# A change to a kernel

A Trainium2 kernel in raw Bass. Each change is traced through the code before it is run; then its result is given, and at the end why.

## The inputs

From the reference program:

~~~python
D_MODEL = 1024
BATCH = 1
SEQ = 256
DEPTH = 2
EPS = 1e-6
MIX_W = 512
N_BRANCH = 4
A_HEADS = 4
A_V_DIM = MIX_W // A_HEADS
A_QK_DIM = A_V_DIM // 2
ATTN_Q_BLOCK = 128
B_HEADS = 4
B_HEAD_DIM = MIX_W // B_HEADS
MOBA_BLOCK = 256
MOBA_TOPK = 3
MOBA_Q_CHUNK = 16
C_WIDTH = MIX_W
C_GROUPS = 8
C_GROUP_DIM = C_WIDTH // C_GROUPS
C_CONV = 4
LRU_C = 8.0
D_HEADS = 4
D_HEAD_DIM = MIX_W // D_HEADS
D_CONV = 4
DELTA_CHUNK = 64
IN_SIZES = (MIX_W, MIX_W, MIX_W,
            MIX_W, MIX_W, MIX_W,
            C_WIDTH, C_WIDTH,
            MIX_W, MIX_W, MIX_W, MIX_W,
            D_HEADS, D_HEADS)
IN_COLS = sum(IN_SIZES)
FFN_DENSE = 2816
N_EXPERTS = 8
TOP_K = 2
FFN_EXPERT = 3584
N_DENSE = (DEPTH + 1) // 2
N_MOE = DEPTH // 2
kernel_name = "hybrid_gated_parallel_mixers_moe"
~~~

The reference program's inputs, by name, type and shape:

~~~text
x: float32 [1, 256, 1024]
norm_mix: float32 [2, 1024]
norm_ffn: float32 [2, 1024]
norm_final: float32 [1024]
w_in: float32 [2, 1024, 6152]
lam_q1: float32 [2, 64]
lam_k1: float32 [2, 64]
lam_q2: float32 [2, 64]
lam_k2: float32 [2, 64]
a_subln: float32 [2, 128]
c_conv_w: float32 [2, 4, 512]
c_conv_b: float32 [2, 512]
c_w_a: float32 [2, 8, 64, 64]
c_b_a: float32 [2, 8, 64]
c_w_x: float32 [2, 8, 64, 64]
c_b_x: float32 [2, 8, 64]
c_lambda: float32 [2, 512]
d_conv_w: float32 [2, 4, 1536]
d_A_log: float32 [2, 4]
d_dt_bias: float32 [2, 4]
d_norm: float32 [2, 128]
w_gate: float32 [2, 1024, 4, 1024]
b_gate: float32 [2, 4, 1024]
w_branch: float32 [2, 4, 512, 1024]
w_out: float32 [2, 1024, 1024]
ffn_w1: float32 [1, 1024, 2816]
ffn_w3: float32 [1, 1024, 2816]
ffn_w2: float32 [1, 2816, 1024]
router: float32 [1, 1024, 8]
moe_w1: float32 [1, 8, 1024, 3584]
moe_w3: float32 [1, 8, 1024, 3584]
moe_w2: float32 [1, 8, 3584, 1024]
~~~

## The kernel

This version passes the check below. Parts that the changes do not touch are left out, as marked.

~~~python
import math
from contextlib import ExitStack
import concourse.bass as bass
from concourse import mybir
F32 = mybir.dt.float32
F32R = mybir.dt.float32r
I32 = mybir.dt.int32
ALU = mybir.AluOpType
ACT = mybir.ActivationFunctionType
AX = mybir.AxisListType.X
P = 128
LAYERS, SEQ, DM = 2, 256, 1024
TT = SEQ // P
KD = DM // P
MIX = 512
# ... lines 16 to 19 left out
UC = 256
UNIT = KD * UC
MIX_SLOTS, FFN_SLOTS = 2, 6
NEG = -1.0e30
LRU_C = 8.0
EXPERTS, TOP_K = 8, 2
FFN, FFE = 2816, 3584
CHUNK = UC
DENSE_CHUNKS, MOE_CHUNKS = FFN // CHUNK, FFE // CHUNK
OVERFLOWS = (TOP_K * SEQ) // (P + 1)
PASSES = EXPERTS + OVERFLOWS
# ... lines 31 to 36 left out
C_IDENT, C_ONES, C_TRI, C_TRIX, C_CAUSAL, C_NEGT = 0, 128, 256, 384, 512, 768
# ... lines 38 to 41 left out
C_COLS = C_HALF + 32
# ... lines 43 to 52 left out
class Order:
    def __init__(self, eng, own):
        self.eng, self.own, self.count, self.open = eng, own, {}, []
    def run(self, ins, sem=None):
        sem = self.own if sem is None else sem
        ins.then_inc(sem, 1)
        self.count[sem.name] = self.count.get(sem.name, 0) + 1
        if sem not in self.open:
            self.open.append(sem)
    def settle(self):
        for sem in self.open:
            self.eng.wait_ge(sem, self.count[sem.name])
        self.open = []
    def step(self, ins, sem=None):
        self.run(ins, sem)
        self.settle()
def mixer_schedule():
# ... lines 70 to 93 left out
    out += chain + attn + [("stage", 0)]
    for j in range(BRANCHES * 4):
        out.append(("branch", j))
        if j % 4 == 0 and j < 12:
# ... lines 98 to 107 stand in the diff
    return last
def hybrid_trunk(nc, x, consts, params, cdiag, mix_units, dense_units, moe_units, norm_final, out):
    with ExitStack() as ctx:
        def sb(name, shape, dt=F32):
            return ctx.enter_context(nc.sbuf_tensor(name, shape, dt))
# ... lines 113 to 117 left out
        con = sb("con", [P, C_COLS])
        par = sb("par", [P, P_COLS])
        h = sb("h", [P, TT, DM])
        raw = [sb(f"raw{i}", [P, UNIT])[:, :] for i in range(MIX_SLOTS)]
        w_hi = [sb(f"w_hi{i}", [P, UNIT])[:, :].bitcast(F32R) for i in range(2)]
# ... lines 123 to 128 stand in the diff
        work_c = sb("work_c", [P, 6, NB, SEQ])
        work_d = sb("work_d", [P, 12 * (SEQ + 3)])
        work_e = sb("work_e", [P, 3, NB * SEQ])
        dcv = sb("dcv", [P, 12, SEQ])
        zt = sb("zt", [P, TT, MIX])
        dexp = sb("dexp", [P, TT, HEADS, P])
        sm = sb("sm", [P, 2, 2, SEQ])
        wT = sb("wT", [P, 2, SEQ])
        def in_gates(b0, b1):
            return gates[:, b0:b1, :].rearrange("p k t -> p (k t)")
        xs = in_gates(0, 8).rearrange("p (a d) -> p a d", a=TT)
# ... lines 140 to 142 left out
        cpad = in_gates(24, 29)[:, 0:NB * (SEQ + 3)].rearrange("p (b t) -> p b t", b=NB)
        dtmp, dusel = (in_gates(b, b + 4).rearrange("p (t h d) -> p t h d", t=TT, h=HEADS) for b in (24, 28))
        ot = zt[:, :, :].rearrange("p t (h d) -> p t h d", h=HEADS)
        banks_all = ctx.enter_context(nc.psum_tensor("banks_all", [P, 8, 512], F32))
        psum = [banks_all[:, i, :] for i in range(8)]
        ident = con[:, C_IDENT:C_IDENT + P]
        ones = con[:, C_ONES:C_ONES + P]
        tri = con[:, C_TRI:C_TRI + P]
        trix = con[:, C_TRIX:C_TRIX + P]
# ... lines 152 to 162 left out
        def heads_of(view):
            return view.rearrange("p (t h d) -> p t h d", t=TT, h=HEADS)
# ... lines 165 to 174 left out
        oT = [view.rearrange("p (b t) -> p b t", b=NB) if view is not None else oT_c[:, :, :]
              for view in (work_e[:, 0, :], work_e[:, 1, :], None, work_e[:, 2, :])]
        staged = [(x_hi[:, 0:NB, :], x_lo[:, 0:NB, :]),
                  tuple(v.rearrange("p (b t) -> p b t", b=NB) for v in (st_hi, st_lo))]
        ffn_raw = raw + [work_c[:, 2 * i:2 * i + 2, :, :].rearrange("p a b t -> p (a b t)") for i in range(3)]
        ffn_raw += [dcv[:, 0:8, :].rearrange("p b t -> p (b t)")]
# ... lines 181 to 186 stand in the diff
        xsel = in_gates(16, 20).rearrange("p (k s) -> p k s", k=KD)
        yexp = in_gates(20, 24)
        at = [0]
        def cols(n):
# ... lines 191 to 203 left out
        def cols2(n):
            at2[0] += n
            return work_d[:, at2[0] - n:at2[0]]
        lg, eq, one1, one2, pick, gsel, member, vslot = (cols2(16) for _ in range(8))
# ... lines 208 to 216 stand in the diff
            sp_arg sp_exp c_conv_ready c_gates_psum c_tanh c_a_t c_coef c_sqrt c_gelu_arg c_gelu_tanh
            ba_psum ba_cols ba_act dg_ready
            d_conv_ready d_tanh_ready d_silu_ready d_tok_psum d_tok_ready d_ss_ready d_rs_ready
            d_unit_ready d_back_psum d_T_ready d_cum_psum d_gcum_ready d_args_ready d_exp_ready d_ub_ready
            d_kk_psum d_u_ready d_xy_init dusel_ready inv_p_psum inv_p_ready inv_x_psum xy_ready
            r0_ready v0_psum v0_ready s_psum s_ready ks_psum ks_taken r1_ready v1_psum v1_ready
            o_psum o_ss_ready o_rs_ready z_tanh d_out_ready d_oT_psum
            at_s_psum at_s_taken at_max_ready at_exp_ready at_w_ready at_t_psum at_t_ready at_o_psum
# ... lines 225 to 230 stand in the diff
        for name in names.split():
            S[name] = sem(name)
        slot_loaded = [sem(f"slot_loaded{i}") for i in range(FFN_SLOTS)]
        def clear_semaphores():
            nums = sorted(s.num for s in sem_list)
            assert nums == list(range(nums[0], nums[-1] + 1))
            with nc.Block() as block:
                @block.sync
                def _(sp):
                    sp.sem_clear(range(nums[0], nums[-1] + 1))
        with nc.Block() as block:
            @block.sync
            def _(sp):
                sp.dma_start(con[:, :], consts).then_inc(S["in_loaded"], 16)
                sp.dma_start(h[:, :, :], x.rearrange("(t p) d -> p t d", p=P)).then_inc(S["in_loaded"], 16)
                sp.wait_ge(S["in_loaded"], 32)
        clear_semaphores()
        def norm_act(act, o):
            for t in range(TT):
                o.run(act.activation(in_gates(8, 12), h[:, t, :], ACT.Square,
                                     scale=DM ** -0.5, accum_out=ss[:, t:t + 1]), S["sumsq_ready"])
                o.settle()
        def pool_rsqrt(pool, o, n, scale, eps, ready):
# ... lines 254 to 279 left out
        def norm_split_act(act, o):
            for t in range(TT):
                for q in range(2):
                    act.wait_ge(S["xraw_ready"], 2 * t + q + 1)
                    cut = (slice(None), slice(4 * q, 4 * q + 4), slice(t * P, (t + 1) * P))
                    o.run(act.activation(x_hi[cut], xraw[cut], ACT.Copy), S["x_hi_ready"])
        def norm_split_dve(dve, o):
            for t in range(TT):
                for q in range(2):
                    dve.wait_ge(S["x_hi_ready"], 2 * t + q + 1)
                    dve.wait_ge(S["xraw_ready"], 2 * t + q + 1)
                    cut = (slice(None), slice(4 * q, 4 * q + 4), slice(t * P, (t + 1) * P))
                    o.run(dve.tensor_tensor(x_lo[cut], xraw[cut], x_hi[cut].bitcast(F32), ALU.subtract),
                          S["x_lo_ready"])
        def softplus_dve(dve, o, n, sem_arg, sem_exp, count):
# ... lines 295 to 297 left out
            dve.wait_ge(sem_exp, count)
# ... lines 299 to 313 left out
        def mixer_block(layer):
            with nc.Block() as block:
                @block.sync
                def _(sp):
# ... lines 318 to 321 left out
                    for u in range(MIX_UNITS):
                        if u >= MIX_SLOTS:
                            sp.wait_ge(S["unit_lo"], 2 * (u - MIX_SLOTS) + 2)
                        sp.dma_start(raw[u % MIX_SLOTS],
                                     mix_units[bass.ds(layer, 1), u, :, :].rearrange("l p c -> p (l c)")
                                     ).then_inc(slot_loaded[u % MIX_SLOTS], 16)
                @block.tensor
                def _(pe):
                    def unit(u, k):
                        return [w[u % 2].rearrange("p (k c) -> p k c", k=k) for w in (w_hi, w_lo)]
                    def proj(j):
# ... lines 333 to 339 left out
                        if U_Z <= u < U_A or u in (16, 17, 22, 23):
                            def operands(a, b, k):
                                return x[b][:, k, f * P:(f + 1) * P], w[a][:, k, :]
                        else:
                            def operands(a, b, k):
# ... lines 345 to 563 left out
                def _(act):
# ... lines 565 to 567 left out
                    def split_hi(half):
                        u, f = divmod(half, 2)
                        if u < MIX_UNITS:
                            if u >= 2:
                                act.wait_ge(S["unit_done"], u - 1)
                            act.wait_ge(slot_loaded[u % MIX_SLOTS], 16 * (u // MIX_SLOTS + 1))
                            cut = (slice(None), slice(f * UNIT // 2, (f + 1) * UNIT // 2))
                            copy(w_hi[u % 2][cut], raw[u % MIX_SLOTS][cut], S["unit_hi"])
# ... lines 576 to 587 left out
                    def proj(j):
# ... lines 589 to 614 left out
                        else:
                            for f in range(2):
                                b = 2 * (u - U_GATE) + f
                                ins = act.activation(gates[:, b, :], bank[:, f, :], ACT.Tanh,
# ... lines 619 to 653 left out
                    def d_tok(part):
                        if part == 0:
                            d_tanh(2)
                        for n in ((0, 1, 2, 3), (4, 5))[part]:
# ... lines 658 to 660 left out
                            copy((qtok, ktok, vtok)[g][:, t], hb(psum[3 + n % 5]), S["d_tok_ready"],
                                 scale=0.5 if g == 2 else 1.0)
# ... lines 663 to 774 left out
                def _(dve):
                    o = Order(dve, S["dve_own"])
                    TMPD = dtmp
                    def split_lo(half):
                        u, f = divmod(half, 2)
                        if u < MIX_UNITS:
                            dve.wait_ge(S["unit_hi"], half + 1)
                            cut = (slice(None), slice(f * UNIT // 2, (f + 1) * UNIT // 2))
                            o.run(dve.tensor_tensor(w_lo[u % 2][cut], raw[u % MIX_SLOTS][cut],
                                                    w_hi[u % 2][cut].bitcast(F32),
                                                    ALU.subtract), S["unit_lo"])
# ... lines 786 to 813 left out
                    def conv(dst, src, w, n0, n1, bias, ready):
                        for tap in range(TAPS):
                            for b in range(n0, n1):
                                col = w[:, b * TAPS + tap:b * TAPS + tap + 1]
                                if tap == 0 and bias is None:
                                    ins = dve.tensor_scalar(dst[:, b, :], src[:, b, 0:SEQ], col, None, ALU.mult)
                                elif tap == 0:
                                    ins = dve.tensor_scalar(dst[:, b, :], src[:, b, 0:SEQ], col, bias[:, b:b + 1],
                                                            ALU.mult, ALU.add)
                                else:
                                    ins = dve.scalar_tensor_tensor(dst[:, b, :], src[:, b, tap:tap + SEQ], col,
# ... lines 825 to 976 left out
                    def at_s(i):
# ... lines 978 to 988 left out
                        scale = (64 if b == 0 else P) ** -0.5
# ... lines 990 to 1013 left out
                    def at_oT(b):
# ... lines 1015 to 1026 left out
                        else:
                            o.settle()
                            dve.sem_inc(S["a_out_ready"], 1)
# ... lines 1030 to 1082 left out
        AHEAD = 2
        def over_chunks(eng, n, step):
            with eng.Fori(0, n // 2) as j:
                step(2 * j, 0, j)
                step(2 * j + 1, 1, j)
            if n % 2:
                step(n - 1, 0, n // 2)
        def load_chunk(sp, source, base, base_half):
            def step(c, half, j):
                sp.wait_ge(S["h13_psum"], base + c + 1)
                for i in range(2):
                    sp.dma_start(ffn_raw[3 * half + i], source(3 * c + i)).then_inc(slot_loaded[3 * half + i], 16)
                sp.wait_ge(S["w2_used"], base + c + 1)
                sp.dma_start(ffn_raw[3 * half + 2], source(3 * c + 2)).then_inc(slot_loaded[3 * half + 2], 16)
            return step
        def pe_chunks(pe, n, base, base_half, xT, width, product):
            def up(c, half, j):
                pe.wait_ge(S["f_hT_ready"], base + c + 1)
                for i in range(2):
                    pe.wait_ge(slot_loaded[3 * half + i], (base_half + j + 1) * 16)
                    w = ffn_raw[3 * half + i].rearrange("p (k c) -> p k c", k=KD)
                    for f in range(2):
                        for k in range(KD):
                            last = pe.matmul(psum[2 * half + i][:, f * width:(f + 1) * width],
                                             w[:, k, f * P:(f + 1) * P], xT[:, k, :], start=(k == 0),
                                             stop=(k == KD - 1))
                last.then_inc(S["h13_psum"], 1)
            def down(c, half, j, first=False, final=False):
                pe.wait_ge(S["f_hT_ready"], base + c + AHEAD + 1)
                pe.wait_ge(slot_loaded[3 * half + 2], (base_half + j + 1) * 16)
                w = ffn_raw[3 * half + 2].rearrange("p (f c) -> p f c", f=2)
                for f in range(2):
                    last = product(hT[half][:, f * width:(f + 1) * width], w[:, f, :], first and f == 0,
                                   final and f == 1)
                last.then_inc(S["w2_used"], 1)
            up(0, 0, 0)
            up(1, 1, 0)
            down(0, 0, 0, first=True)
            with pe.Fori(0, (n - 2) // 2) as j:
                up(2 * j + 2, 0, j + 1)
                down(2 * j + 1, 1, j)
                up(2 * j + 3, 1, j + 1)
                down(2 * j + 2, 0, j + 1)
            if n % 2:
                up(n - 1, 0, n // 2)
                down(n - 2, 1, n // 2 - 1)
                down(n - 1, 0, n // 2, final=True)
            else:
                down(n - 1, 1, n // 2 - 1, final=True)
        def act_chunk(act, base, width):
            def step(c, half, j):
                act.wait_ge(S["h13_psum"], base + c + AHEAD + 1)
                act.wait_ge(S["f_hT_ready"], base + c + 1)
                act.activation(fth[half][:, 0:2 * width], psum[2 * half][:, 0:2 * width], ACT.Tanh,
                               scale=0.5).then_inc(S["f_tanh"], 1)
            return step
        def dve_chunk(dve, base, width):
            def step(c, half, j):
                n = 2 * width
                dve.wait_ge(S["f_tanh"], base + c + 1)
                dve.scalar_tensor_tensor(fs[half][:, 0:n], fth[half][:, 0:n], 1.0, psum[2 * half][:, 0:n],
                                         ALU.add, ALU.mult).then_inc(S["f_h_ready"], 1)
                dve.wait_ge(S["w2_used"], base + c + 1)
                dve.wait_ge(S["f_h_ready"], base + c + 1)
                dve.tensor_tensor(hT[half][:, 0:n], fs[half][:, 0:n], psum[2 * half + 1][:, 0:n],
                                  ALU.mult).then_inc(S["f_hT_ready"], 1)
            return step
        def dense_block():
            with nc.Block() as block:
                @block.sync
                def _(sp):
                    over_chunks(sp, DENSE_CHUNKS, load_chunk(
                        sp, lambda u: dense_units[bass.ds(u, 1), :, :].rearrange("l p c -> p (l c)"), 0, 0))
                    sp.wait_ge(S["w2_used"], DENSE_CHUNKS + AHEAD)
                @block.tensor
                def _(pe):
                    pe.sem_inc(S["h13_psum"], AHEAD)
                    pe.sem_inc(S["w2_used"], AHEAD)
                    norm_pe(pe)
                    pe.wait_ge(S["xraw_ready"], 4)
                    def product(lhsT, w, first, final):
                        for t in range(TT):
                            for n in range(2):
                                last = pe.matmul(psum[4 + 2 * t + n][:, :], lhsT[:, t * P:(t + 1) * P],
                                                 w[:, n * 512:(n + 1) * 512], start=first, stop=final)
                        return last
                    pe_chunks(pe, DENSE_CHUNKS, 0, 0, xraw, SEQ, product)
                @block.scalar
                def _(act):
                    norm_act(act, Order(act, S["act_own"]))
                    over_chunks(act, DENSE_CHUNKS, act_chunk(act, 0, SEQ))
# ... lines 1174 to 1177 left out
                def _(dve):
                    o = Order(dve, S["dve_own"])
                    dve.sem_inc(S["f_hT_ready"], AHEAD)
                    norm_dve(dve, o, par_of("norm_ffn"))
                    over_chunks(dve, DENSE_CHUNKS, dve_chunk(dve, 0, SEQ))
                    dve.wait_ge(S["w2_used"], DENSE_CHUNKS + AHEAD)
                    for t in range(TT):
                        for n in range(2):
                            v = h[:, t, n * 512:(n + 1) * 512]
# ... lines 1187 to 1210 stand in the diff
                    for t in range(TT):
                        for k in range(KD):
                            last = pe.matmul(psum[0][:, 8 * t:8 * t + 8], xraw[:, k, t * P:(t + 1) * P], r[:, k, :],
                                             start=(k == 0), stop=(k == KD - 1))
                    last.then_inc(S["rt_psum"], 1)
                    pe.wait_ge(S["rt_member"], 1)
                    m = member.rearrange("p (t e) -> p t e", t=TT)
                    pe.matmul(psum[1][:, 0:8], trix, m[:, 0, :], start=True, stop=True)
                    pe.matmul(psum[1][:, 8:16], ones, m[:, 0, :], start=True, stop=False)
                    pe.matmul(psum[1][:, 8:16], trix, m[:, 1, :], start=False, stop=True)
# ... lines 1221 to 1284 stand in the diff
                    erev = con[:, C_EREV:C_EREV + EXPERTS]
                    def te(c):
                        return c.rearrange("p (t e) -> p t e", t=TT)
                    def each_t(row):
                        return row.unsqueeze(1).to_broadcast([P, TT, EXPERTS])
                    def each_e(c):
                        return c.unsqueeze(2).to_broadcast([P, TT, EXPERTS])
                    def best(src, value, chosen):
                        o.step(dve.tensor_reduce(value, te(src), AX, ALU.max))
                        o.step(dve.tensor_tensor(te(eq), te(src), each_e(value), ALU.is_equal))
                        o.step(dve.tensor_tensor(te(eq), te(eq), each_t(erev), ALU.mult))
                        o.step(dve.tensor_reduce(fi, te(eq), AX, ALU.max))
                        o.step(dve.tensor_tensor(te(chosen), each_t(erev), each_e(fi), ALU.is_equal))
# ... lines 1298 to 1303 left out
                    o.step(dve.tensor_tensor(dm, m1, m0, ALU.subtract), S["rt_arg"])
# ... lines 1305 to 1314 left out
                    o.step(dve.tensor_scalar(over, psum[1][:, 16:24], float(P), None, ALU.is_gt))
                    o.step(dve.memset(onesE, 1.0))
                    o.step(dve.tensor_tensor_scan(incl, onesE, over, 0.0, ALU.mult, ALU.add))
                    o.step(dve.tensor_tensor(pos, incl, over, ALU.subtract))
                    so = slot_of.rearrange("p (t q) -> p t q", t=TT)
                    go = gate_of.rearrange("p (t q) -> p t q", t=TT)
# ... lines 1321 to 1327 stand in the diff
                        o.step(dve.scalar_tensor_tensor(sq, pos, float(q), over, ALU.is_equal, ALU.mult))
                        o.step(dve.tensor_tensor(tmp8, sq, eidx, ALU.mult))
                        o.step(dve.tensor_reduce(table[:, EXPERTS + q:EXPERTS + q + 1], tmp8, AX, ALU.add))
                        for src, dst, shift in ((vslot, so, -float(P)), (gsel, go, 0.0)):
                            o.step(dve.tensor_tensor(te(pick), te(src), each_t(sq), ALU.mult))
                            o.step(dve.tensor_reduce(fi, te(pick), AX, ALU.add))
# ... lines 1334 to 1366 stand in the diff
            with nc.If(layer < 1):
                dense_block()
            with nc.Else():
                moe_block()
            clear_semaphores()
        with nc.Block() as block:
            gain_row = raw[0][:, 0:DM]
            @block.sync
            def _(sp):
                sp.dma_start(gain_row, norm_final).then_inc(S["in_loaded"], 16)
                for t in range(TT):
                    sp.wait_ge(S["xs_ready"], t + 1)
                    sp.dma_start(out[t * P:(t + 1) * P, :], xs[:, t, :]).then_inc(S["out_stored"], 16)
                sp.wait_ge(S["out_stored"], TT * 16)
# ... lines 1381 to 1477 left out
~~~

## The check

Each version is built for the chip and then run in the instruction-level simulator with its race detector on. The run must end, and the outputs must be finite and agree with the reference within bounds. A version can fail by a data race, a semaphore race, a deadlock, NaN or inf, wrong values, a read of memory that it has not written, or a refusal by the build. The simulator fills memory that was never written with NaN and refuses most reads of bytes that still belong to an earlier tile.

## Change 1, to the kernel above

~~~diff
--- before.py
+++ after.py
@@ -98,10 +98,10 @@
             out.append(("stage", j // 4 + 1))
     out += [("out", j) for j in range(DM // UC)]
     return out
-def product3(pe, out, operands, n, hi_ready=None, lo_ready=None, count=0):
+def product3(pe, out, operands, n, hi_ready=None, lo_ready=None, count=None):
     for i, (a, b) in enumerate(((0, 0), (0, 1), (1, 0))):
         for k in range(n):
-            if k % (n // 2) == 0 and b == 0 and count:
+            if k % (n // 2) == 0 and b == 0 and count is not None:
                 pe.wait_ge(lo_ready if a else hi_ready, count + k // (n // 2))
             lhsT, rhs = operands(a, b, k)
             last = pe.matmul(out, lhsT, rhs, start=(i == 0 and k == 0), stop=(i == 2 and k == n - 1))
@@ -123,6 +123,8 @@
         w_lo = [sb(f"w_lo{i}", [P, UNIT])[:, :].bitcast(F32R) for i in range(2)]
         x_hi, x_lo = (sb(n, [P, KD, SEQ])[:, :, :].bitcast(F32R) for n in ("x_hi", "x_lo"))
         st_hi, st_lo = (sb(n, [P, 4 * SEQ])[:, :].bitcast(F32R) for n in ("st_hi", "st_lo"))
+        ht_hi, ht_lo = ([v[:, i * CHUNK:(i + 1) * CHUNK].bitcast(F32R) for i in range(2)]
+                        for v in (sb("ht_hi", [P, 2 * CHUNK]), sb("ht_lo", [P, 2 * CHUNK])))
         small = sb("small", [P, 512])
         gates = sb("gates", [P, BRANCHES * KD, SEQ])
         oT_c = sb("oT_c", [P, NB, SEQ])
@@ -181,6 +183,10 @@
         hT = [dexp[:, :, :, :].rearrange("p t h d -> p (t h d)")[:, i * 512:(i + 1) * 512] for i in range(2)]
         fth = [in_gates(28, 32)[:, i * 512:(i + 1) * 512] for i in range(2)]
         fs = [in_gates(24, 28)[:, i * 512:(i + 1) * 512] for i in range(2)]
+        hf = [zt[:, i, 0:CHUNK] for i in range(2)]
+        w_parts = [(w_hi[0], w_lo[0]), (w_hi[1], w_lo[1]),
+                   tuple(v.rearrange("p k t -> p (k t)") for v in (x_hi, x_lo))]
+        xsel_hi, xsel_lo = (v.rearrange("p (k s) -> p k s", k=KD) for v in (st_hi, st_lo))
         sel = sm[:, 0, :, 0:P]
         selg = sm[:, 1, :, 0:P]
         selgT = wT[:, 0, :]
@@ -208,9 +214,9 @@
         m0, m1, dm, em, p0, p1, fi = (cols2(2) for _ in range(7))
         cnt, over, pos, incl, tmp8, onesE = (cols2(EXPERTS) for _ in range(6))
         selq = cols2(OVERFLOWS * EXPERTS)
-        slot_of, gate_of = cols2(TT * PASSES), cols2(TT * PASSES)
-        table = cols2(PASSES + 1)
-        table_i = sb("table_i", [P, PASSES + 1], I32)
+        slot_of, gate_of = cols2(TT * (PASSES + 1)), cols2(TT * (PASSES + 1))
+        table = cols2(PASSES + 2)
+        table_i = sb("table_i", [P, PASSES + 2], I32)
         names = """in_loaded small_loaded act_own dve_own pool_own
             sumsq_ready rstd_ready xs_ready xT_psum xraw_ready x_hi_ready x_lo_ready
             unit_hi unit_lo unit_done proj_evac st_hi_ready st_lo_ready acc_hi_ready acc_lo_ready
@@ -225,6 +231,8 @@
             at_o_taken a_ss_ready a_rs_ready a_out_ready at_oT_psum lam_arg lam_exp
             c_out_ready oA_ready oB_ready oD_ready br_psum br_taken acc_ready out_psum
             h13_psum f_tanh f_h_ready f_hT_ready y_psum w13_used w2_used f_out_taken
+            h1_psum h3_psum hT_psum f_s_ready f_hi_ready f_lo_ready
+            loads_over w1_hi w1_lo w3_hi w3_lo w2_hi w2_lo xsel_ready xsel_hi_ready xsel_lo_ready
             rt_psum rt_arg rt_exp rt_member rank_psum table_ready
             sel_ready gather_psum gather_ready selT_psum selT_ready y_ready scat_psum scat_taken out_stored"""
         S = {}
@@ -1187,24 +1195,42 @@
                             o.run(dve.scalar_tensor_tensor(v, psum[4 + 2 * t + n][:, :], 0.5, v, ALU.mult, ALU.add))
                     o.settle()
         def moe_block():
-            n_passes = PASSES
+            n = MOE_CHUNKS
+            kinds = ("w1", "w3", "w2")
+            def half_of(view, f):
+                return view[:, f * UNIT // 2:(f + 1) * UNIT // 2]
             with nc.Block() as block:
                 @block.sync
                 def _(sp):
+                    def load(row, i, slot):
+                        sp.dma_start(ffn_raw[2 * i + slot], moe_units[row, :, :].rearrange("l p c -> p (l c)")
+                                     ).then_inc(slot_loaded[2 * i + slot], 16)
+                    def load_chunk_of(expert, c, q, slot):
+                        for i, kind in enumerate(kinds):
+                            sp.wait_ge(S[kind + "_lo"], 2 * q - 2)
+                            load(bass.ds((expert * n + c) * 3 + i, 1), i, slot)
+                    for c in range(2):
+                        for i in range(3):
+                            load(slice(3 * c + i, 3 * c + i + 1), i, c)
                     sp.wait_ge(S["table_ready"], 1)
-                    total = sp.value_load(table_i[0:1, PASSES:PASSES + 1], min_val=EXPERTS, max_val=PASSES)
-                    with sp.Fori(0, n_passes) as p:
+                    total = sp.value_load(table_i[0:1, PASSES + 1:PASSES + 2], min_val=EXPERTS, max_val=PASSES)
+                    with sp.Fori(0, PASSES) as p:
                         expert = sp.value_load(table_i[0:1, bass.ds(p, 1)], min_val=0, max_val=EXPERTS - 1)
+                        after = sp.value_load(table_i[0:1, bass.ds(p + 1, 1)], min_val=0, max_val=EXPERTS - 1)
                         with sp.If(p < total):
-                            over_chunks(sp, MOE_CHUNKS, load_chunk(
-                                sp, lambda u: moe_units[bass.ds(expert * (3 * MOE_CHUNKS) + u, 1), :, :]
-                                .rearrange("l p c -> p (l c)"), p * MOE_CHUNKS, p * (MOE_CHUNKS // 2)))
+                            with sp.Fori(0, (n - 2) // 2) as j:
+                                for k in range(2):
+                                    load_chunk_of(expert, 2 * j + 2 + k, p * n + 2 * j + 2 + k, k)
+                            for k in range(2):
+                                load_chunk_of(after, k, p * n + n + k, k)
                         with sp.Else():
                             sp.nop()
+                    for slot in slot_loaded:
+                        sp.wait_ge(slot, total * (n // 2 * 16) + 16)
+                    sp.sem_inc(S["loads_over"], 1)
                 @block.tensor
                 def _(pe):
-                    pe.sem_inc(S["h13_psum"], AHEAD)
-                    pe.sem_inc(S["w2_used"], AHEAD)
+                    pe.sem_inc(S["w2_used"], 1)
                     norm_pe(pe)
                     pe.wait_ge(S["xraw_ready"], 4)
                     r = par_of("router").rearrange("p (k e) -> p k e", k=KD)
@@ -1221,64 +1247,159 @@
                     pe.matmul(psum[1][:, 16:24], ones, m[:, 0, :], start=True, stop=False)
                     pe.matmul(psum[1][:, 16:24], ones, m[:, 1, :], start=False, stop=True).then_inc(S["rank_psum"], 1)
                     pe.wait_ge(S["table_ready"], 1)
-                    total = pe.value_load(table_i[0:1, PASSES:PASSES + 1], min_val=EXPERTS, max_val=PASSES)
-                    with pe.Fori(0, n_passes) as p:
+                    total = pe.value_load(table_i[0:1, PASSES + 1:PASSES + 2], min_val=EXPERTS, max_val=PASSES)
+                    def gather(p):
+                        for k in range(KD):
+                            for t in range(TT):
+                                last = pe.matmul(psum[6 + k // 4][:, (k % 4) * P:(k % 4 + 1) * P],
+                                                 xs[:, t, k * P:(k + 1) * P], sel[:, t, :], start=(t == 0),
+                                                 stop=(t == TT - 1))
+                        last.then_inc(S["gather_psum"], 1)
+                    def scatter(t, p):
+                        pe.wait_ge(S["y_ready"], p * 2 + 2)
+                        pe.wait_ge(S["selT_ready"], p + 1)
+                        pe.wait_ge(S["scat_taken"], p * 4 + 2 * t + 2)
+                        for m in range(2):
+                            last = pe.matmul(psum[6 + m][:, :], selgT[:, t * P:(t + 1) * P],
+                                             yexp[:, m * 512:(m + 1) * 512], start=True, stop=True)
+                        last.then_inc(S["scat_psum"], 1)
+                    def up(i, par_, q):
+                        w = [v.rearrange("p (k c) -> p k c", k=KD) for v in w_parts[i]]
+                        x = (xsel_hi, xsel_lo)
+                        product3(pe, psum[par_][:, i * CHUNK:(i + 1) * CHUNK],
+                                 lambda a, b, k: (x[b][:, k, :], w[a][:, k, :]), KD,
+                                 S[kinds[i] + "_hi"], S[kinds[i] + "_lo"], q * 2 + 1
+                                 ).then_inc(S[("h1_psum", "h3_psum")[i]], 1)
+                    def turn(par_, q):
+                        pe.wait_ge(S["f_h_ready"], q + 1)
+                        for f in range(2):
+                            last = pe.transpose(psum[2 + par_][:, f * P:(f + 1) * P], hf[par_][:, f * P:(f + 1) * P],
+                                                ident)
+                        last.then_inc(S["hT_psum"], 1)
+                    def down(par_, q, first=False, final=False):
+                        w = [v.rearrange("p (f c) -> p f c", f=2) for v in w_parts[2]]
+                        x = (ht_hi[par_], ht_lo[par_])
+                        pe.wait_ge(S["f_lo_ready"], q + 1)
+                        for i, (a, b) in enumerate(((0, 0), (0, 1), (1, 0))):
+                            for f in range(2):
+                                if b == 0:
+                                    pe.wait_ge(S["w2_lo" if a else "w2_hi"], q * 2 + f + 1)
+                                for m in range(2):
+                                    last = pe.matmul(psum[4 + m][:, :], x[b][:, f * P:(f + 1) * P],
+                                                     w[a][:, f, m * 512:(m + 1) * 512],
+                                                     start=first and i == 0 and f == 0, stop=final and i == 2 and f == 1)
+                        last.then_inc(S["w2_used"], 1)
+                    def step(par_, q):
+                        up(0, par_, q)
+                        turn(1 - par_, q - 1)
+                        up(1, par_, q)
+                        down(1 - par_, q - 1)
+                    pe.wait_ge(S["sel_ready"], 1)
+                    gather(0)
+                    with pe.Fori(0, PASSES) as p:
                         with pe.If(p < total):
-                            pe.wait_ge(S["sel_ready"], p + 1)
-                            pe.wait_ge(S["scat_taken"], p * 4 + 4)
-                            for k in range(KD):
-                                for t in range(TT):
-                                    last = pe.matmul(psum[6 + k // 4][:, (k % 4) * P:(k % 4 + 1) * P],
-                                                     xs[:, t, k * P:(k + 1) * P], sel[:, t, :], start=(t == 0),
-                                                     stop=(t == TT - 1))
-                            last.then_inc(S["gather_psum"], 1)
+                            q0 = p * n
+                            pe.wait_ge(S["xsel_lo_ready"], p * 2 + 2)
+                            up(0, 0, q0)
+                            scatter(0, p)
+                            up(1, 0, q0)
+                            scatter(1, p)
+                            up(0, 1, q0 + 1)
+                            turn(0, q0)
+                            pe.wait_ge(S["scat_taken"], p * 4 + 6)
                             for t in range(TT):
-                                last = pe.transpose(psum[4][:, t * P:(t + 1) * P], selg[:, t, :], ident)
+                                last = pe.transpose(psum[6][:, t * P:(t + 1) * P], selg[:, t, :], ident)
                             last.then_inc(S["selT_psum"], 1)
-                            pe.wait_ge(S["gather_ready"], p * 2 + 2)
-                            pe.wait_ge(S["selT_ready"], p + 1)
-                            def product(lhsT, w, first, final):
-                                for n in range(2):
-                                    last = pe.matmul(psum[4 + n][:, :], lhsT, w[:, n * 512:(n + 1) * 512],
-                                                     start=first, stop=final)
-                                return last
-                            pe_chunks(pe, MOE_CHUNKS, p * MOE_CHUNKS, p * (MOE_CHUNKS // 2), xsel, P, product)
-                            pe.wait_ge(S["y_ready"], p * 2 + 2)
-                            for t in range(TT):
-                                if t == 1:
-                                    pe.wait_ge(S["scat_taken"], p * 4 + 6)
-                                for n in range(2):
-                                    last = pe.matmul(psum[6 + n][:, :], selgT[:, t * P:(t + 1) * P],
-                                                     yexp[:, n * 512:(n + 1) * 512], start=True, stop=True)
-                                last.then_inc(S["scat_psum"], 1)
+                            up(1, 1, q0 + 1)
+                            down(0, q0, first=True)
+                            with pe.Fori(0, (n - 2) // 2) as j:
+                                for k in range(2):
+                                    step(k, q0 + 2 * j + 2 + k)
+                            pe.wait_ge(S["sel_ready"], p + 2)
+                            pe.wait_ge(S["selT_ready"], p + 2)
+                            gather(p + 1)
+                            turn(1, q0 + n - 1)
+                            down(1, q0 + n - 1, final=True)
                         with pe.Else():
                             pe.nop()
+                    for t in range(TT):
+                        scatter(t, total)
                 @block.scalar
                 def _(act):
                     norm_act(act, Order(act, S["act_own"]))
+                    def split_hi(i, q, slot, loads):
+                        act.wait_ge(slot_loaded[2 * i + slot], loads * 16)
+                        for f in range(2):
+                            act.activation(half_of(w_parts[i][0], f), half_of(ffn_raw[2 * i + slot], f),
+                                           ACT.Copy).then_inc(S[kinds[i] + "_hi"], 1)
+                    for i in range(2):
+                        split_hi(i, 0, 0, 1)
+                    for m in range(2):
+                        act.activation(yexp[:, m * 512:(m + 1) * 512], con[:, 0:512], ACT.Copy,
+                                       scale=0.0).then_inc(S["y_ready"], 1)
+                    act.activation(selgT, con[:, 0:SEQ], ACT.Copy, scale=0.0).then_inc(S["selT_ready"], 1)
                     act.wait_ge(S["rt_arg"], 1)
                     act.activation(em, dm, ACT.Exp).then_inc(S["rt_exp"], 1)
                     act.wait_ge(S["table_ready"], 1)
-                    total = act.value_load(table_i[0:1, PASSES:PASSES + 1], min_val=EXPERTS, max_val=PASSES)
-                    with act.Fori(0, n_passes) as p:
+                    total = act.value_load(table_i[0:1, PASSES + 1:PASSES + 2], min_val=EXPERTS, max_val=PASSES)
+                    def xsel_split(p):
+                        for m in range(2):
+                            act.wait_ge(S["xsel_ready"], p * 2 + m + 1)
+                            act.activation(xsel_hi[:, 4 * m:4 * m + 4, :], xsel[:, 4 * m:4 * m + 4, :],
+                                           ACT.Copy).then_inc(S["xsel_hi_ready"], 1)
+                    def hidden_hi(par_, q):
+                        act.wait_ge(S["hT_psum"], q + 1)
+                        act.activation(ht_hi[par_], psum[2 + par_][:, 0:CHUNK], ACT.Copy).then_inc(S["f_hi_ready"], 1)
+                    def step(par_, q, pairs, first=False, p=None):
+                        act.wait_ge(S["h1_psum"], q + 1)
+                        act.activation(fth[par_][:, 0:CHUNK], psum[par_][:, 0:CHUNK], ACT.Tanh,
+                                       scale=0.5).then_inc(S["f_tanh"], 1)
+                        if not first:
+                            hidden_hi(1 - par_, q - 1)
+                        split_hi(0, q + 1, 1 - par_, pairs + 1 + par_)
+                        act.wait_ge(S["h3_psum"], q + 1)
+                        split_hi(1, q + 1, 1 - par_, pairs + 1 + par_)
+                        act.wait_ge(S["w2_used"], q + 1)
+                        split_hi(2, q, par_, pairs + 1)
+                    xsel_split(0)
+                    with act.Fori(0, PASSES) as p:
                         with act.If(p < total):
+                            q0, pairs = p * n, p * (n // 2)
+                            step(0, q0, pairs, first=True)
+                            step(1, q0 + 1, pairs)
                             act.wait_ge(S["selT_psum"], p + 1)
-                            act.activation(selgT, psum[4][:, 0:SEQ], ACT.Copy).then_inc(S["selT_ready"], 1)
-                            over_chunks(act, MOE_CHUNKS, act_chunk(act, p * MOE_CHUNKS, P))
-                            act.wait_ge(S["w2_used"], p * MOE_CHUNKS + MOE_CHUNKS + AHEAD)
-                            for n in range(2):
-                                act.activation(yexp[:, n * 512:(n + 1) * 512], psum[4 + n][:, :],
+                            act.activation(selgT, psum[6][:, 0:SEQ], ACT.Copy).then_inc(S["selT_ready"], 1)
+                            with act.Fori(0, (n - 2) // 2) as j:
+                                for k in range(2):
+                                    step(k, q0 + 2 * j + 2 + k, pairs + j + 1)
+                            hidden_hi(1, q0 + n - 1)
+                            xsel_split(p + 1)
+                            act.wait_ge(S["w2_used"], q0 + n + 1)
+                            for m in range(2):
+                                act.activation(yexp[:, m * 512:(m + 1) * 512], psum[4 + m][:, :],
                                                ACT.Copy).then_inc(S["y_ready"], 1)
                         with act.Else():
                             act.nop()
                 @block.gpsimd
                 def _(pool):
                     norm_pool(pool, Order(pool, S["pool_own"]))
+                    pool.wait_ge(S["table_ready"], 1)
+                    total = pool.value_load(table_i[0:1, PASSES + 1:PASSES + 2], min_val=EXPERTS, max_val=PASSES)
+                    with pool.Fori(0, PASSES) as p:
+                        with pool.If(p < total):
+                            with pool.Fori(0, n // 2) as j:
+                                for k in range(2):
+                                    for f in range(2):
+                                        pool.wait_ge(S["w2_hi"], (p * n + 2 * j + k) * 2 + f + 1)
+                                        pool.tensor_tensor(half_of(w_parts[2][1], f), half_of(ffn_raw[4 + k], f),
+                                                           half_of(w_parts[2][0], f).bitcast(F32),
+                                                           ALU.subtract).then_inc(S["w2_lo"], 1)
+                        with pool.Else():
+                            pool.nop()
                 @block.vector
                 def _(dve):
                     o = Order(dve, S["dve_own"])
-                    dve.sem_inc(S["f_hT_ready"], AHEAD)
-                    dve.sem_inc(S["scat_taken"], 4)
+                    dve.sem_inc(S["scat_taken"], 2)
                     norm_dve(dve, o, par_of("norm_ffn"))
                     o.settle()
                     eidx = con[:, C_EIDX:C_EIDX + EXPERTS]
@@ -1321,7 +1442,10 @@
                     o.run(dve.tensor_copy(so[:, :, 0:EXPERTS], te(vslot)))
                     o.run(dve.tensor_copy(go[:, :, 0:EXPERTS], te(gsel)))
                     o.run(dve.tensor_copy(table[:, 0:EXPERTS], eidx))
-                    o.run(dve.tensor_scalar(table[:, PASSES:PASSES + 1], incl[:, EXPERTS - 1:EXPERTS], float(EXPERTS),
+                    o.run(dve.memset(so[:, :, PASSES:PASSES + 1], -1.0))
+                    o.run(dve.memset(go[:, :, PASSES:PASSES + 1], 0.0))
+                    o.run(dve.memset(table[:, PASSES:PASSES + 1], 0.0))
+                    o.run(dve.tensor_scalar(table[:, PASSES + 1:PASSES + 2], incl[:, EXPERTS - 1:EXPERTS], float(EXPERTS),
                                             None, ALU.add))
                     for q in range(OVERFLOWS):
                         sq = selq[:, q * EXPERTS:(q + 1) * EXPERTS]
@@ -1334,33 +1458,85 @@
                             o.step(dve.tensor_scalar(dst[:, :, EXPERTS + q], fi, shift, None, ALU.add))
                     o.settle()
                     o.step(dve.tensor_copy(table_i[:, :], table), S["table_ready"])
-                    total = dve.value_load(table_i[0:1, PASSES:PASSES + 1], min_val=EXPERTS, max_val=PASSES)
+                    total = dve.value_load(table_i[0:1, PASSES + 1:PASSES + 2], min_val=EXPERTS, max_val=PASSES)
                     iota = con[:, C_IOTA:C_IOTA + P]
                     gain = par_of("norm_ffn")
-                    with dve.Fori(0, n_passes) as p:
+                    def select(p):
+                        for t in range(TT):
+                            dve.tensor_scalar(sel[:, t, :], iota, so[:, t, bass.ds(p, 1)], None, ALU.is_equal)
+                        for t in range(TT):
+                            ins = dve.tensor_scalar(selg[:, t, :], iota, so[:, t, bass.ds(p, 1)],
+                                                    go[:, t, bass.ds(p, 1)], ALU.is_equal, ALU.mult)
+                        ins.then_inc(S["sel_ready"], 1)
+                    def xsel_gain(p):
+                        dve.wait_ge(S["gather_psum"], p + 1)
+                        for m in range(2):
+                            dve.tensor_tensor(xsel[:, 4 * m:4 * m + 4, :],
+                                              psum[6 + m][:, :].rearrange("p (k s) -> p k s", k=4),
+                                              gain[:, 4 * m:4 * m + 4].unsqueeze(2).to_broadcast([P, 4, P]),
+                                              ALU.mult).then_inc(S["xsel_ready"], 1)
+                    def xsel_split(p):
+                        for m in range(2):
+                            dve.wait_ge(S["xsel_hi_ready"], p * 2 + m + 1)
+                            cut = (slice(None), slice(4 * m, 4 * m + 4), slice(None))
+                            dve.tensor_tensor(xsel_lo[cut], xsel[cut], xsel_hi[cut].bitcast(F32),
+                                              ALU.subtract).then_inc(S["xsel_lo_ready"], 1)
+                    def split_lo(i, q, slot):
+                        for f in range(2):
+                            dve.wait_ge(S[kinds[i] + "_hi"], q * 2 + f + 1)
+                            dve.tensor_tensor(half_of(w_parts[i][1], f), half_of(ffn_raw[2 * i + slot], f),
+                                              half_of(w_parts[i][0], f).bitcast(F32),
+                                              ALU.subtract).then_inc(S[kinds[i] + "_lo"], 1)
+                    def hidden_lo(par_, q):
+                        dve.wait_ge(S["f_hi_ready"], q + 1)
+                        dve.tensor_tensor(ht_lo[par_], psum[2 + par_][:, 0:CHUNK], ht_hi[par_].bitcast(F32),
+                                          ALU.subtract).then_inc(S["f_lo_ready"], 1)
+                    def scatter_add(t, p):
+                        dve.wait_ge(S["scat_psum"], p * 2 + t + 1)
+                        for m in range(2):
+                            v = h[:, t, m * 512:(m + 1) * 512]
+                            dve.scalar_tensor_tensor(v, psum[6 + m][:, :], 0.5, v, ALU.mult,
+                                                     ALU.add).then_inc(S["scat_taken"], 1)
+                    def step(par_, q, first_pass=None):
+                        dve.wait_ge(S["f_tanh"], q + 1)
+                        dve.scalar_tensor_tensor(fs[par_][:, 0:CHUNK], fth[par_][:, 0:CHUNK], 1.0,
+                                                 psum[par_][:, 0:CHUNK], ALU.add, ALU.mult
+                                                 ).then_inc(S["f_s_ready"], 1)
+                        if first_pass is None:
+                            hidden_lo(1 - par_, q - 1)
+                        split_lo(0, q + 1, 1 - par_)
+                        if first_pass is not None:
+                            scatter_add(0, first_pass)
+                        dve.wait_ge(S["h3_psum"], q + 1)
+                        dve.wait_ge(S["f_s_ready"], q + 1)
+                        dve.tensor_tensor(hf[par_], fs[par_][:, 0:CHUNK], psum[par_][:, CHUNK:2 * CHUNK],
+                                          ALU.mult).then_inc(S["f_h_ready"], 1)
+                        split_lo(1, q + 1, 1 - par_)
+                        if first_pass is not None:
+                            scatter_add(1, first_pass)
+                    select(0)
+                    for i in range(2):
+                        split_lo(i, 0, 0)
+                    xsel_gain(0)
+                    xsel_split(0)
+                    with dve.Fori(0, PASSES) as p:
                         with dve.If(p < total):
-                            for t in range(TT):
-                                dve.tensor_scalar(sel[:, t, :], iota, so[:, t, bass.ds(p, 1)], None, ALU.is_equal)
-                            for t in range(TT):
-                                ins = dve.tensor_scalar(selg[:, t, :], iota, so[:, t, bass.ds(p, 1)],
-                                                        go[:, t, bass.ds(p, 1)], ALU.is_equal, ALU.mult)
-                            ins.then_inc(S["sel_ready"], 1)
+                            q0 = p * n
+                            step(0, q0, first_pass=p)
+                            step(1, q0 + 1)
                             dve.wait_ge(S["gather_psum"], p + 1)
-                            for q in range(2):
-                                dve.tensor_tensor(xsel[:, 4 * q:4 * q + 4, :],
-                                                  psum[6 + q][:, :].rearrange("p (k s) -> p k s", k=4),
-                                                  gain[:, 4 * q:4 * q + 4].unsqueeze(2).to_broadcast([P, 4, P]),
-                                                  ALU.mult).then_inc(S["gather_ready"], 1)
-                            over_chunks(dve, MOE_CHUNKS, dve_chunk(dve, p * MOE_CHUNKS, P))
-                            dve.wait_ge(S["scat_taken"], p * 4 + 4)
-                            for t in range(TT):
-                                dve.wait_ge(S["scat_psum"], p * 2 + t + 1)
-                                for n in range(2):
-                                    v = h[:, t, n * 512:(n + 1) * 512]
-                                    dve.scalar_tensor_tensor(v, psum[6 + n][:, :], 0.5, v, ALU.mult,
-                                                             ALU.add).then_inc(S["scat_taken"], 1)
+                            dve.wait_ge(S["selT_psum"], p + 1)
+                            select(p + 1)
+                            with dve.Fori(0, (n - 2) // 2) as j:
+                                for k in range(2):
+                                    step(k, q0 + 2 * j + 2 + k)
+                            xsel_gain(p + 1)
+                            hidden_lo(1, q0 + n - 1)
+                            xsel_split(p + 1)
                         with dve.Else():
                             dve.nop()
+                    for t in range(TT):
+                        scatter_add(t, total)
         with nc.Fori(0, LAYERS) as layer:
             mixer_block(layer)
             clear_semaphores()
~~~

### Trace

1. Hunks in diff order.
 - `product3`: default `count=None`, guard `count is not None`.
 - New SBUF tensors `ht_hi`, `ht_lo`, [128, 512] fp32 each.
 - Views: `hf` on `zt`, `w_parts` on `w_hi/w_lo` and `x_hi/x_lo`, `xsel_hi/lo` on `st_hi/st_lo`.
 - `slot_of`, `gate_of`, `table`, `table_i` grow by one pass entry.
 - 16 semaphore names are added.
 - SP: loads ahead, slots `ffn_raw[2*i+slot]`, final slot waits.
 - PE: gather, scatter, up, turn, down; banks 0/1 up, 2/3 transpose, 4/5 y, 6/7 gather, scatter and selT.
 - ACT: hi splits, tanh, selgT, yexp. Pool: w2 lo split. DVE: w1/w3 lo splits, selection, hidden values, scatter add.

2. Sizes. n = 3584/256 = 14; OVERFLOWS = 512//129 = 3; PASSES = 11. `UNIT` = 2048, and `x_hi` holds 8*256 = 2048. `st_hi` holds 1024 = 8*128. `table` has 13 columns: 0..10 experts, 11 zero, 12 the total. `bass.ds(p + 1, 1)` reaches 11, written by `memset(table[:, PASSES:PASSES + 1], 0.0)`. `so` column 11 is -1 and `go` column 11 is 0, so `select(11)` reads written bytes. For total = 8, unused column 8 is 0 - 128 and matches no iota value. SBUF growth is 4 KiB; `par`, `con` and lines 113-117 are not fully printed, so no total can be formed.

3. Are loads safe against their readers? Chunk q waits `S[kind + "_lo"], 2 * q - 2`, meaning chunk q-2 is fully split. q=2 waits 2; q=13 waits 24; q=14 waits 26. Lo waits hi, so both readers are finished. Each slot gets 1 + 7*total loads, and `total * (n // 2 * 16) + 16` is exactly that. Two DMAs never share a slot semaphore in flight, which avoids the Trainium skill's DMA warning in "DMA: Bandwidth & Descriptors". The clear after the block finds no DMA pending.

4. ACT load counts. `step(0, q0, pairs)` asks `pairs+1` on slot 1 for chunk 1. `step(1, q0+1, pairs)` asks `pairs+2` on slot 0 for chunk 2. At j=5, k=1 it asks pairs+6+2 = pairs+8 on slot 0 for chunk 14, the eighth. `split_hi(2, q, par_, pairs + 1)` for q=0 asks 1. All agree.

5. Operand reuse. `w_hi[0]` for q+1 is written after `h1_psum >= q+1`; `w_hi[1]` after `h3_psum >= q+1`. x_hi for chunk q follows `w2_used >= q+1`; with one starting credit this means downs 0..q-1 are complete. Pool writes x_lo after `w2_hi`, inheriting that order, and has SBUF operands only. `ht_hi[par_]` for q is rewritten in ACT step q+1, after step q proved down(q-1) complete. `hf[par_]` is rewritten after `hidden_lo(q-2)`, which follows its transpose.

6. Does the prologue deadlock? PE waits `sel_ready >= 1`, which DVE gives in `select(0)`. `gather(0)` feeds `xsel_gain(0)`, ACT splits hi, DVE splits lo to 2, and PE's `xsel_lo_ready >= 2` passes. `scatter(0, 0)` needs y_ready 2, selT_ready 1 and scat_taken 2, all credited. `scatter(1, 0)` needs 4, given by `scatter_add(0, 0)` before DVE's h3 wait. The selT wait is 6, met after `scatter_add(1, 0)`. DVE and ACT then wait `selT_psum >= 1`, behind step(1), whose h3_psum comes from `up(1, 1, q0+1)`; PE reaches it unhindered.

7. Middle and last trips. Step q on PE needs w1_lo(q) and w3_lo(q), made in DVE step q-1, and f_h(q-1) for `turn`. ACT step q waits down(q-1), which PE issues after up(1, q). No cycle appears. At the pass end, gather(p+1) needs sel_ready p+2 and selT_ready p+2, both given early. DVE then runs xsel_gain, hidden_lo, xsel_split while ACT runs hidden_hi and xsel_split. The last scatter overwrites banks 6/7 after `y_ready >= 2*total+2`, which ACT gives only after waiting on both phantom `xsel_ready` increments.

8. The removed DVE wait `scat_taken, p * 4 + 4` guarded the read of `h`. Now scatter_add(t, p) waits `scat_psum`, and PE issued that scatter only after `scat_taken >= 4p+2t+2`, covering the previous pass's writes. Closed transitively.

9. Arithmetic. `up` gives [slot, ffn], `turn` transposes, and `down` contracts ffn against `w2` as `(f c)`. The 0.5 factor sits in `scatter_add`. Banks 4/5 get `start` once per bank, with no other group there. In bank par_, `up(1)`'s start clears bits after the h1 group is finished, so h1 data survive.

10. Who else is in bank par_ while `up(1)` runs? PE writes `psum[par_][:, i * CHUNK:(i + 1) * CHUNK]`: h1 in columns 0..255 and h3 in 256..511 of one 2 KiB bank. After h1, `h1_psum` rises and ACT runs `act.activation(fth[par_][:, 0:CHUNK], psum[par_][:, 0:CHUNK], ACT.Tanh`. PE's next writes to the bank, `up(1, par_, q)`, wait only w3_hi and w3_lo for q, plus turn's `f_h_ready >= q`. Take q=4: w3 chunk 4 was split in ACT and DVE step 3, and f_h_ready 4 is chunk 3's. Nothing on PE waits for f_tanh or f_s_ready of chunk 4. So ACT's tanh read, then DVE's `fs` read of the same half, stand unordered with PE's 128-partition writes to that bank.

11. Do disjoint columns excuse this? The Trainium skill's PSUM page says no: a TensorE write and a ScalarE or VectorE read in one bank and quadrant collide even at disjoint columns, raise an error and return wrong data. The old blocks kept h1 and h3 in separate banks and signalled after both. At pass starts only `scatter(0, p)` intervenes, and for p>0 its waits concern earlier results too. Whether the detector works by bank or by byte is not printed; by byte these accesses do not overlap.

12. Is the early `yexp` zeroing safe? It fills gates 20..24 before the router. The place of `xraw` is in omitted lines (123-128 or 140-142). If it covered 20..24, PE's router read would race too; this stays open. Omitted callers of `product3` that pass an explicit 0 cannot be judged either.

13. Weighing. Counts, values and progress close. The fault met first is step 10: ACT and DVE reading bank par_ while PE fills its other half, in pass 0, chunk 0 onward. The forecast is a PSUM bank conflict; the doubt is whether the detector judges by bank.

Verdict before the run: it fails with a data race (chance of passing: 42 in 100).

### Result

The version failed with a data race.

~~~text
PsumBankConflict: PSUM bank conflict (core 0): Activation READ(banks_all) and the earlier PE WRITE(banks_all) both use PSUM bank 0, partitions 0-31, and nothing orders them: the earlier instruction is PE instruction #6338 and engine Activation is only synchronized with PE instructions through #6321.
Prior Instruction I-6652 :  PE Matmult out=[dt.float32@banks_all_set+256:[[4096, 128], [1, 256]]] in=[dt.float32r@w_hi1_set+1536:[[2048, 128], [1, 256]], dt.float32r@st_lo_set+768:[[1024, 128], [1, 128]]] start_tensor_calc=False stop_tensor_calc=False tile_size=(128, 128) tile_position=(0, 0) 
Current Instruction I-7067 : ACT Activation wait:S[h1_psum]>=R[Activation_tmp_7064] out=[dt.float32@gates_set+7168:[[8192, 128], [1, 256]]] in=[dt.float32@banks_all_set:[[4096, 128], [1, 256]], 0, 0.5, 0] func=ActivationFunctionType.Tanh  update:S[f_tanh]++1
~~~

## Trying a fix

Step 10 found this fault. PE #6338 (I-6652) is `up(1, ...)` writing from column 256 of bank 0; Activation, synchronized only through #6321, is the tanh read I-7067. PE needs `f_s_ready` for chunk q, which covers both h1 readers, before `up(1, par_, q)`.

~~~diff
--- before.py
+++ after.py
@@ -1267,4 +1267,6 @@
                         w = [v.rearrange("p (k c) -> p k c", k=KD) for v in w_parts[i]]
                         x = (xsel_hi, xsel_lo)
+                        if i == 1:
+                            pe.wait_ge(S["f_s_ready"], q + 1)
                         product3(pe, psum[par_][:, i * CHUNK:(i + 1) * CHUNK],
                                  lambda a, b, k: (x[b][:, k, :], w[a][:, k, :]), KD,
~~~

`f_s_ready` of q follows DVE's read of h1, which waits on `f_tanh`, so both reads precede the h3 writes. Progress holds: the DVE read comes first in its step and needs only h1 and earlier work, and `scatter(1, p)` is issued before chunk q0+1 needs it. The later bank 6/7 handovers recount as ordered. The remaining risk is a second fault in left-out lines or in values, which the stop in pass 0 hid. Chance of passing: 82 in 100.

The patched version passed the check.

The run confirms that the added order lifts the refusal with correct values; the patched version was not run on a chip. It cures the fault: the readers of h1 finish before h3 is written. It gives up overlapping `up(1, par_, q)` with them. Separate banks for h1 and h3 would also keep the accesses apart, but the changed block already uses all eight banks, so another use would have to give one up. "needs only h1 and earlier work" omits the same chunk's tanh, awaited through `f_tanh`.

## Why change 1 failed

The rule comes from the message and the Trainium skill's PSUM page: two engines may not touch one bank and quadrant at once. By that page's measurements a chip can raise the error and give the tanh wrong inputs when the accesses overlap in time (not run). Before the change, `psum[2 * half + i]` gave each product a bank, and `h13_psum` rose after both.

The trace in hindsight. The forecast was right. Step 10 decided it, and step 11 applied the bank rule to disjoint columns. Step 12 is false in part: it puts `xraw` possibly in "omitted lines (123-128 or 140-142)", but 123 to 128 stand in the diff and hold no `xraw`; of these, just 140 to 142 are left out. The result settles the doubt of steps 11 and 13: the detector judges by bank, since the two column ranges are disjoint. The early `yexp` write and the callers of `product3`, both resting on left-out lines, stand unchanged in the patched version, which the simulator accepted. Step 10's DVE read of the h1 half belongs to the same fault, and the added wait covers it; the message names the ACT read.

To carry over. When a change packs two matmul results into halves of one PSUM bank and signals each separately, check that every ScalarE or VectorE access to the first half is ordered either before or after the matmuls that fill the second in the same 32-partition quadrant; disjoint columns do not help.
